# A change to a kernel

A Trainium2 kernel in Tile for eight cores. Each change is traced through the code before it is run; then its result is given, and at the end why.

## The inputs

From the reference program:

~~~python
D_MODEL = 1024
BATCH = 1
SEQ = 1024
DEPTH = 2
N_META = 16
EXPAND = 2
D_INNER = EXPAND * D_MODEL
BLOCK = 128
ROPE_THETA = 10000.0
EPS = 1e-6
NEG_INF = -1e30
MLA_HEADS = 8
MLA_Q_RANK = 384
MLA_KV_RANK = 256
MLA_NOPE = 128
MLA_ROPE = 64
MLA_QK = MLA_NOPE + MLA_ROPE
MLA_V = 128
MLA_WIDTH = MLA_HEADS * MLA_V
SWA_HEADS = 8
SWA_KV_HEADS = 2
SWA_REP = SWA_HEADS // SWA_KV_HEADS
SWA_HEAD_DIM = 128
SWA_WINDOW = 128
SWA_WIDTH = SWA_HEADS * SWA_HEAD_DIM
SWA_KV_WIDTH = SWA_KV_HEADS * SWA_HEAD_DIM
LRU_WIDTH = D_INNER
LRU_BLOCKS = 16
LRU_BLOCK_DIM = LRU_WIDTH // LRU_BLOCKS
LRU_C = 8.0
CONV_WIDTH = 4
CONV_PAD_LEFT = 2
CONV_PAD_RIGHT = 1
EVEN_SPLITS = (MLA_Q_RANK, MLA_KV_RANK, MLA_ROPE, SWA_WIDTH, SWA_KV_WIDTH, SWA_KV_WIDTH, D_INNER)
EVEN_IN = MLA_Q_RANK + MLA_KV_RANK + MLA_ROPE + SWA_WIDTH + 2 * SWA_KV_WIDTH + D_INNER
ODD_SPLITS = (LRU_WIDTH, D_INNER)
ODD_IN = LRU_WIDTH + D_INNER
N_EVEN = (DEPTH + 1) // 2
N_ODD = DEPTH // 2
~~~

The reference program's inputs, by name, type and shape, before any split over the cores:

~~~text
x: bfloat16 [1, 1024, 1024]
meta_tokens: bfloat16 [16, 1024]
norm_g: bfloat16 [2, 1024]
even_w_in: bfloat16 [1, 1024, 4288]
mla_g_q_lat: bfloat16 [1, 384]
mla_g_kv_lat: bfloat16 [1, 256]
mla_w_uq: bfloat16 [1, 384, 8, 192]
mla_w_ukv: bfloat16 [1, 256, 8, 256]
mla_g_qn: bfloat16 [1, 192]
mla_g_kn: bfloat16 [1, 192]
swa_g_qn: bfloat16 [1, 128]
swa_g_kn: bfloat16 [1, 128]
swa_sink: bfloat16 [1, 8]
even_w_out: bfloat16 [1, 2048, 1024]
odd_w_in: bfloat16 [1, 1024, 4096]
lru_conv_w: bfloat16 [1, 4, 2048]
lru_conv_b: bfloat16 [1, 2048]
lru_w_a: bfloat16 [1, 2, 16, 128, 128]
lru_b_a: bfloat16 [1, 2, 2048]
lru_w_x: bfloat16 [1, 2, 16, 128, 128]
lru_b_x: bfloat16 [1, 2, 2048]
lru_lambda: bfloat16 [1, 2, 2048]
odd_w_out: bfloat16 [1, 2048, 1024]
~~~

## The kernel

This version passes the check below. Parts that the changes do not touch are left out, as marked.

~~~python
import numpy as np
import concourse.bass as bass
from concourse import mybir
from concourse.replica_groups import PhysicalAddress, get_dma_mask_from_physical, logical_to_physical_core_id
BF = mybir.dt.bfloat16
FP = mybir.dt.float32
HF = mybir.dt.float16
ACT = mybir.ActivationFunctionType
ALU = mybir.AluOpType
AX = mybir.AxisListType
W8 = ("core_a", "core_b", "hbm")
GROUPS = [list(range(8))]
T = 1040
# ... lines 14 to 69 left out
def kernel(tc, ins, outs):
    nc = tc.nc
    import contextlib
    te, ve, se, gp, sy = nc.tensor, nc.vector, nc.scalar, nc.gpsimd, nc.sync
# ... lines 74 to 84 left out
    with contextlib.ExitStack() as es:
        cst = es.enter_context(tc.sbuf_pool(name="cst", bufs=1))
        esp = contextlib.ExitStack()
        psS = esp.enter_context(tc.tile_pool(name="psS", bufs=1, space=bass.MemoryType.PSUM))
        esa = contextlib.ExitStack()
        psA = esa.enter_context(tc.tile_pool(name="psA", bufs=1, space=bass.MemoryType.PSUM))
        def ph(shape=(128, 512), dt=FP, name="h"):
            return psA.tile(list(shape), dt, name=name, tag="h", bufs=6)
        def psw(shape, dt=FP, name="sw"):
            return psS.tile(shape, dt, name=name, tag="sw", bufs=1)
        def psm(shape, dt=FP, name="sm"):
            return psS.tile(shape, dt, name=name, tag="sm", bufs=1)
        es0 = contextlib.ExitStack()
        p0 = es0.enter_context(tc.sbuf_pool(name="p0", bufs=1))
# ... lines 99 to 101 left out
        R_, M_ = slice(0, 1024), slice(1024, 1040)
# ... lines 103 to 106 left out
        xm = p0.tile([16, 1024], BF, name="xm", tag="th", bufs=2)
        xm2 = cst.tile([2, 1024], BF, name="xm2")
        con = cst.tile([128, con_np.shape[1]], BF, name="con")
# ... lines 110 to 119 left out
        gp.memset(rows1[:], 0.0)
        sy.dma_start(out=xt[:], in_=ins["x"][0])
        se.dma_start(out=xm[:], in_=ins["meta_tokens"][:, :])
        sy.dma_start(out=con[:, 0:576], in_=con_d[:, 0:576])
        se.dma_start(out=g0b[:], in_=ins["norm_g"][0:1, :].to_broadcast([128, 1024]))
        conh0 = con[:, 0:320].bitcast(HF)
        identh, onesh, perm64 = conh0[:, 0:128], conh0[:, 128:256], conh0[:, 256:320]
        identb, onesb = con[:, 320:448], con[:, 448:576]
# ... lines 128 to 132 left out
        GQN, GQR, GKN = 0, 1, 2
# ... lines 134 to 140 left out
        for h in range(2):
            ks_ = slice(4 * h, 4 * h + 4)
            sy.dma_start(out=w_sp[:, ks_, 0:704], in_=win[:, ks_, 0:704])
# ... lines 144 to 152 left out
        wps = ph(name="wps")
# ... lines 154 to 157 left out
        def rstd(out, in_, d, tmp):
            p = in_.shape[0]
            se.activation(tmp, in_, ACT.Ln, bias=epsc[0:p, :], scale=1.0 / d)
            se.activation(out, tmp, ACT.Exp, scale=-0.5)
# ... lines 162 to 167 left out
        junk = p0.tile([128, 1024], BF, name="junk", tag="mpt", bufs=3)
        junk2 = p0.tile([16, 1024], BF, name="junk2", tag="th", bufs=2)
        se.activation(junk[:], xt[:], ACT.Square, accum_out=zst[:])
        ve.tensor_tensor(junk2[:], xm[:], xm[:], ALU.mult)
        ve.tensor_reduce(mst[:], junk2[:], AX.X, ALU.add)
        rstd(zr[:], zst[:], 1024.0, zl[:])
        rstd(mrs[:], mst[:], 1024.0, mls[:])
        zt = p0.tile([128, 1024], HF, name="zt", tag="mpt", bufs=3)
# ... lines 176 to 178 left out
        for h in range(2):
            hs_ = slice(h * 512, h * 512 + 512)
            ve.scalar_tensor_tensor(zt[:, hs_], xt[:, hs_], zr[:, 0:1], g0b[:, hs_], ALU.mult, ALU.mult)
            zp = ph([128, 4, 128], HF, name="zps")
            zps.append(zp)
            for k in range(4):
                kk = 4 * h + k
                te.transpose(zp[:, k], zt[:, kk * 128:(kk + 1) * 128], identh)
# ... lines 187 to 193 left out
        def nosync(a, b):
            tc.add_manual_dep(a.ins, b.ins.name,
                              mybir.DependencyInfo(mybir.DependencyClass.NoSync, mybir.DependencyReason.DATA),
                              reason="issue order")
        def gate_dma(trig):
            n = len(paced)
            m = gp.memset(pace[:, n:n + 1], 0.0)
# ... lines 201 to 209 left out
        zm = p0.tile([16, 1024], HF, name="zm", tag="th", bufs=2)
        ve.scalar_tensor_tensor(zm[:], xm[:], mrs[:], g0b[0:16], ALU.mult, ALU.mult)
        zpm = psw([128, 8, 16], HF, name="zpm")
        for k in range(8):
            te.transpose(zpm[:, k], zm[:, k * 128:(k + 1) * 128], identh[0:16, 0:16])
# ... lines 215 to 226 left out
        row1(GQN, ins["mla_g_qn"][:, 0:128])
# ... lines 228 to 230 left out
        row1(GKN, ins["mla_g_kn"][:, 0:128])
# ... lines 232 to 238 left out
        sy.dma_start(out=sink[:], in_=ins["swa_sink"][0:1, 0:1].to_broadcast([128, 1]))
# ... lines 240 to 243 left out
        met = p0.tile([128, 8, 16], HF, name="met")
        kp2 = p0.tile([128, 2, 144], HF, name="kp2")
        cols0 = cst.tile([128, 32], FP, name="cols0")
        rps0 = psm([128, 32], BF, name="rps0")
        te.transpose(rps0[:], rows0[:], identb[0:32, 0:32])
        ve.tensor_copy(cols0[:], rps0[:])
        lps = []
        for col, nb in ((0, 3), (384, 2)):
            lp = ph([128, nb, 144], name="lp")
# ... lines 253 to 258 left out
            se.activation(sq[:], lp[:], ACT.Square)
            lps.append(sq)
        pp = psm([64, 144], name="pp")
        for k in range(8):
            te.matmul(pp[:], w_sp[:, k, 640:704], zc[:, k], start=k == 0, stop=k == 7)
        lst = [ph((128, 144), name="lst")[:] for _ in range(2)]
        rs = p0.tile([128, 2, 144], FP, name="lrs")
        rl = p0.tile([128, 2, 144], FP, name="lrl")
        def lat_stats(i, nb, dim):
            for b in range(nb):
                te.matmul(lst[i], onesb, lps[2 * i + 1][:, b], start=b == 0, stop=b == nb - 1)
            rstd(rs[:, i], lst[i], dim, rl[:, i])
        def lat_out(i, nb, off, mb):
            lp = lps[2 * i]
            r3 = rs[:, i:i + 1]
            ve.tensor_tensor(sndA[:, off:off + nb * 128].rearrange("p (b f) -> p b f", b=nb), lp[:, :, 0:128],
                             r3[:, :, 0:128].to_broadcast([128, nb, 128]), ALU.mult)
            return ve.tensor_tensor(met[:, mb:mb + nb], lp[:, :, 128:144],
                                    r3[:, :, 128:144].to_broadcast([128, nb, 16]), ALU.mult)
        lat_stats(0, 3, 384.0)
        psq = p0.tile([64, 144], BF, name="psq")
        se.activation(psq[:], pp[:], ACT.Square)
# ... lines 281 to 284 left out
        pst = psw([128, 2, 144], name="pst")
        te.matmul(pst[:, 0], onesb[0:64, :], psq[:], start=True, stop=True)
        te.matmul(pst[0:64, 1], identh[0:64, 0:64], pab[:, 0], start=True, stop=False)
# ... lines 288 to 293 left out
        ve.tensor_copy(met[:, 5], kp2[:, 0, 128:144])
# ... lines 295 to 301 left out
        wuf = p0.tile([128, 3, 256], HF, name="wuf")
        wkf = p0.tile([128, 2, 256], HF, name="wkf")
        for k in range(2):
            gpi = gp.tensor_scalar(wkf[:, k], wukv[:, k], cols0[:, GKL + k:GKL + k + 1], 1.0, ALU.mult, ALU.mult)
            nosync(gpi, acopy)
        for k in range(3):
            gpi = gp.tensor_scalar(wuf[:, k, 0:192], wuq[:, k], cols0[:, GQL + k:GQL + k + 1], 1.0, ALU.mult, ALU.mult)
            nosync(gpi, acopy)
        gp.tensor_copy(wuf[:, :, 192:224], wuf[:, :, 160:192])
        gp.tensor_copy(wuf[:, :, 224:256], wuf[:, :, 128:160])
        gs = p0.tile([128, 2, T], HF, name="gs")
        CS = (slice(0, 512), slice(512, 1024))
        def gate(m, c, alloc, act=False):
# ... lines 315 to 317 left out
            (se.copy if act else ve.tensor_copy)(gs[:, m, CS[c]], gb[:])
        def gate_meta():
            gm = ph([128, 2, 16], name="gm")
            for m in range(2):
                for k in range(8):
                    te.matmul(gm[:, m], w_g[:, k, m], zc[:, k, 128:144], start=k == 0, stop=k == 7)
            ve.tensor_copy(gs[:, :, M_], gm[:])
        def silu(m):
            th = p0.tile([128, T], HF, name="thg", tag="th", bufs=2)
            se.activation(th[:], gs[:, m], ACT.Tanh, scale=0.5)
            ve.tensor_scalar(th[:], th[:], 1.0, 0.5, ALU.add, ALU.mult)
            ve.tensor_tensor(gs[:, m], th[:], gs[:, m], ALU.mult)
        sqq = p0.tile([128, T], BF, name="sqq", tag="th", bufs=2)
        qraw = p0.tile([128, T], HF, name="qraw", tag="qraw")
        qm = psm([128, 16], name="qm")
        for c in range(2):
            qb = ph(name="qb")
            for k in range(8):
                te.matmul(qb[:], w_q[:, k], zall[:, 4 * c:4 * c + 4, k, :], start=k == 0, stop=k == 7)
            se.activation(sqq[:, CS[c]], qb[:], ACT.Square)
            ve.tensor_scalar(qraw[:, CS[c]], qb[:], cols0[:, SGQ:SGQ + 1], None, ALU.mult)
        for k in range(8):
            te.matmul(qm[:], w_q[:, k], zc[:, k, 128:144], start=k == 0, stop=k == 7)
        se.activation(sqq[:, M_], qm[:], ACT.Square)
        ve.tensor_scalar(qraw[:, M_], qm[:], cols0[:, SGQ:SGQ + 1], None, ALU.mult)
# ... lines 343 to 356 stand in the diff
        ssq = psw([128, 9], name="ssq")
        qstats(ssq, [(sqq, 128)])
        scq = p0.tile([128, 9], FP, name="scq")
        nscq = p0.tile([128, 9], FP, name="nscq")
        qscale(nscq, scq, ssq, 128)
        cols = cst.tile([128, 64], FP, name="cols")
        rps1 = psw([128, 64], BF, name="rps1")
        te.transpose(rps1[:], rows1[:], identb[0:64, 0:64])
        ve.tensor_copy(cols[:], rps1[:])
        mm_ = psm([128, 5, 16], name="mm_")
        ksq = p0.tile([128, T], BF, name="ksq", tag="sqt", bufs=2)
        rkb = p0.tile([128, T], FP, name="rkb", tag="D")
        k1T = p0.tile([128, T], HF, name="k1T")
        k2T = p0.tile([128, T], HF, name="k2T")
        q1T = p0.tile([128, T], HF, name="q1T")
        q2T = p0.tile([128, T], HF, name="q2T")
        sq1 = p0.tile([128, T], BF, name="sq1", tag="sqt", bufs=2)
        sq2 = p0.tile([128, T], BF, name="sq2", tag="th", bufs=2)
        tmg = p0.tile([128, T], HF, name="tmg")
        t_i = gp.tensor_scalar(tmg[:], tab[:, 2], cols[:, GQR:GQR + 1], 1.0, ALU.mult, ALU.mult)
        qab = p0.tile([128, 2, T], HF, name="qab")
        for q in range(2):
            q_i = gp.tensor_tensor(qab[:, q], qraw[:], tab[:, q], ALU.mult)
            nosync(q_i, t_i)
        k1p, k2p = [], []
        for c in range(2):
            kk = ph(name="k1p")
            k1p.append(kk)
            for k in range(2):
                te.matmul(kk[:], wkf[:, k, 0:128],
                          latA[:, 4 * c:4 * c + 4, SKV + k * 128:SKV + k * 128 + 128], start=k == 0, stop=k == 1)
            se.activation(ksq[:, CS[c]], kk[:], ACT.Square)
        for k in range(2):
            te.matmul(mm_[:, 2], wkf[:, k, 0:128], met[:, 3 + k], start=k == 0, stop=k == 1)
        te.matmul(mm_[:, 3], duph, met[:, 5], start=True, stop=True)
        se.activation(ksq[:, M_], mm_[:, 2], ACT.Square)
        def uq(co, c):
            pb = ph(name="uq")
            for k in range(3):
# ... lines 396 to 404 stand in the diff
            return p_
        def q2(c):
            p_ = uq(128, c)
            ve.tensor_tensor(q2T[:, CS[c]], p_[:], tmg[:, CS[c]], ALU.mult)
            se.activation(sq2[0:64, CS[c]], p_[0:64], ACT.Square)
        q10 = q1(0)
        for c in range(2):
            rk_ = ph(name="rkp")
            te.matmul(rk_[:], onesb, ksq[:, CS[c]], start=True, stop=False)
            te.matmul(rk_[:], selh, latA[:, 4 * c:4 * c + 4, SKP:SKP + 128], start=False, stop=True)
            se.activation(rkb[:, CS[c]], rk_[:], ACT.Ln, bias=epsc[:], scale=1.0 / 192)
        te.matmul(mm_[:, 4], onesb, ksq[:, M_], start=True, stop=False)
        te.matmul(mm_[:, 4], selh, met[:, 5], start=False, stop=True)
        se.activation(rkb[:, M_], mm_[:, 4], ACT.Ln, bias=epsc[:], scale=1.0 / 192)
        se.activation(sq1[:, CS[0]], q10[:], ACT.Square)
        spl = cst.tile([128, 4], FP, name="spl")
        ab = cst.tile([128, 4], FP, name="ab")
# ... lines 422 to 427 stand in the diff
        for b in range(2):
            for k in range(8):
                te.matmul(kp[:, b], w_sp[:, k, 704 + b * 128:704 + b * 128 + 128], zc[:, k],
                          start=k == 0, stop=k == 7)
        for c in range(2):
            se.activation(rkb[:, CS[c]], rkb[:, CS[c]], ACT.Exp, scale=-0.5)
        se.activation(rkb[:, M_], rkb[:, M_], ACT.Exp, scale=-0.5)
        sqk = p0.tile([128, 2, 144], BF, name="sqk")
        se.activation(sqk[:], kp[:], ACT.Square)
        q11 = q1(1)
        kst = ph([128, 2, 144], name="kst")
        te.matmul(kst[:], onesb, sqk[:], start=True, stop=True)
        for c in range(2):
            k2 = ph(name="k2p")
            k2p.append(k2)
            te.matmul(k2[:], duph, latA[:, 4 * c:4 * c + 4, SKP:SKP + 128], start=True, stop=True)
        krs = p0.tile([128, 2, 144], FP, name="krs")
        krl = p0.tile([128, 2, 144], FP, name="krl")
        rstd(krs[:], kst[:], 128.0, krl[:])
# ... lines 447 to 452 stand in the diff
        kn_ = p0.tile([128, 2, 144], HF, name="kn_")
        ve.scalar_tensor_tensor(kn_[:], kp[:], cols0[:, SGK:SGK + 1], krs[:], ALU.mult, ALU.mult)
        kab = p0.tile([128, 2, 2, 144], HF, name="kab")
# ... lines 456 to 461 stand in the diff
        te.matmul(kro[:], permh, kab[:, 1], start=False, stop=True)
        ve.tensor_copy(sndB[:, SKS:SKS + 256].rearrange("p (b f) -> p b f", b=2), kro[:, :, 0:128])
        latB = p0.tile([128, 8, NB], HF, name="latB")
        kcopy = gate_dma(coll(latB[:], sndB[:], "s2", repeat="R p f -> S p R f"))
        for c in range(2):
            ve.tensor_tensor(k2T[:, CS[c]], k2p[c][:], rkb[:, CS[c]], ALU.mult)
        q2(1)
        vv = p0.tile([128, 9, 128], HF, name="vv")
        for t0 in (0, 4, 8):
            nt = 4 if t0 < 8 else 1
            n = 128 if t0 < 8 else 16
            vp = ph([128, 4, 128], name="vp")
            for t in range(t0, t0 + nt):
                for k in range(2):
# ... lines 476 to 495 stand in the diff
        for c in range(8):
            ld(w0[:, 2 * c:2 * c + 2], w0v[:, 2 * c:2 * c + 2], kcopy)
        w1r = cst.tile([128, 8, 4, 128], BF, name="w1r")
        w1v = ins["odd_w_in"][0].rearrange("(k p) e -> p k e", p=128)
        ld(w1r[:, :, 0:2], w1v[:, :, bass.ds(pid * 256, 256)].rearrange("p k (j f) -> p k j f", j=2), kcopy)
        ld(w1r[:, :, 2:4], w1v[:, :, bass.ds(pid * 256 + 2048, 256)].rearrange("p k (j f) -> p k j f", j=2), kcopy)
        wlr = cst.tile([128, 2, 2, 2, 128], BF, name="wlr")
        for q, nm in enumerate(("lru_w_a", "lru_w_x")):
            for d in range(2):
                ld(wlr[:, q, d], ins[nm][0, d].rearrange("j p e -> p j e"), kcopy)
        w1f = w1r.bitcast(HF) if hasattr(w1r, "bitcast") else w1r[:].bitcast(HF)
        ld(xm2[:], ins["meta_tokens"][bass.ds(pid * 2, 2), :], kcopy)
        se.preload_act_table(ACT.Tanh)
        ksT = p0.tile([128, T], HF, name="ksT")
        vsw = p0.tile([128, 8, 128], HF, name="vsw")
        vsmw = p0.tile([16, 128], HF, name="vsmw")
        def kv_swa():
            ve.tensor_copy(ksT[:, R_].rearrange("p (r f) -> p r f", r=8), latB[:, :, bass.ds(g4 * 128 + SKS, 128)])
            ve.tensor_copy(ksT[:, M_], met[:, bass.ds(g4 + 6, 1), :].rearrange("p a f -> p (a f)"))
            ve.tensor_copy(vsw[:], latB[:, :, bass.ds(g4 * 128 + SVS, 128)])
            ve.tensor_copy(vsmw[:], vsm[:, bass.ds(g4 * 128, 128)])
        nsink = p0.tile([128, 1], FP, name="nsink")
        ve.tensor_scalar(nsink[:], sink[:], -1.0, None, ALU.mult)
        ys = [cst.tile([128, 8, 130], BF, name="ys%d" % m) for m in range(2)]
        snm = p0.tile([128, 9], FP, name="snm")
        sl_ = p0.tile([128, 9], FP, name="sl_")
        gp.memset(snm[:], 0.0)
        gp.memset(sl_[:], 0.5)
# ... lines 524 to 527 left out
        gp.memset(onec[:], -1.0)
        sinkf = p0.tile([128, 1], FP, name="sinkf")
        ve.tensor_copy(sinkf[:], sink[:])
        st = {}
# ... lines 532 to 537 left out
        def swa_s(t):
# ... lines 539 to 541 left out
            sc = psw([128, 400], name="sc")
            st["sc", t] = sc
            if t == 8:
                te.matmul(sc[0:n, 0:128], qt, ksT[:, 0:128], start=True, stop=False)
                te.matmul(sc[0:n, 0:128], identb[0:16, 0:16], masks[0:16, 256:384], start=False, stop=True)
                te.matmul(sc[0:n, 128:144], qt, ksT[:, M_], start=True, stop=True)
            else:
                if 0 < t < 7:
# ... lines 550 to 552 left out
                    te.matmul(sc[:, 0:256], identb, masks[:, 0:256], start=False, stop=True)
                else:
                    kb = 1 if t == 0 else 6
                    mo = 128 if t == 0 else 0
                    te.matmul(sc[:, 128:256], qt, ksT[:, kb * 128:kb * 128 + 128], start=True, stop=False)
                    te.matmul(sc[:, 128:256], identb, masks[:, mo:mo + 128], start=False, stop=True)
                te.matmul(sc[:, 256:384], qt, ksT[:, tc0:tc0 + 128], start=True, stop=True)
                te.matmul(sc[:, 384:400], qt, ksT[:, M_], start=True, stop=True)
        def swa_max(t):
            n = 128 if t < 8 else 16
            _, lo, hi, _ = kbs_of(t)
            ve.tensor_reduce(smr[0:n, t:t + 1], st["sc", t][0:n, lo:hi], AX.X, ALU.max)
            ve.tensor_scalar(snm[0:n, t:t + 1], smr[0:n, t:t + 1], nscq[0:n, t:t + 1], nsink[0:n, :], ALU.mult, ALU.min)
        def swa_exp(t):
            n = 128 if t < 8 else 16
            _, lo, hi, _ = kbs_of(t)
            pt = p0.tile([128, 400], HF, name="spt", tag="spt", bufs=2)
            st["pt", t] = pt
            se.activation(pt[0:n, lo:hi], st["sc", t][0:n, lo:hi], ACT.Exp, bias=snm[0:n, t:t + 1],
                          scale=scq[0:n, t:t + 1], accum_out=sl_[0:n, t:t + 1])
            se.activation(ssk[0:n, t:t + 1], snm[0:n, t:t + 1], ACT.Exp, bias=sinkf[0:n, :])
        def swa_norm(t):
            n = 128 if t < 8 else 16
            _, lo, hi, _ = kbs_of(t)
            c_ = slice(t, t + 1)
            pt = st["pt", t]
            eng = gp if t < 7 else ve
            eng.tensor_tensor(slv[0:n, c_], sl_[0:n, c_], ssk[0:n, c_], ALU.add)
            if t < 7:
                gp.tensor_tensor(slv[0:n, c_], slv[0:n, c_], onec[0:n, :], ALU.pow)
            else:
                ve.reciprocal(slv[0:n, c_], slv[0:n, c_])
            eng.tensor_scalar(pt[0:n, lo:hi], pt[0:n, lo:hi], slv[0:n, c_], 1.0, ALU.mult, ALU.mult)
        def swa_tr(t):
            n = 128 if t < 8 else 16
            kbs, _, _, mcol = kbs_of(t)
            nk = len(kbs)
            pt = st["pt", t]
            ptp = psm([128, 8, 128], HF, name="ptp")
            st["ptp", t] = ptp
            for i, (co, kb) in enumerate(kbs):
                te.transpose(ptp[:, i, 0:n], pt[0:n, co:co + 128], identh[0:n, 0:n])
            te.transpose(ptp[0:16, 3, 0:n], pt[0:n, mcol:mcol + 16], identh[0:n, 0:n])
            pts = p0.tile([128, 4, 128], HF, name="pts", tag="pts", bufs=2)
            st["pts", t] = pts
            se.copy(pts[:, 0:nk, 0:n], ptp[:, 0:nk, 0:n])
            se.copy(pts[0:16, 3, 0:n], ptp[0:16, 3, 0:n])
        def swa_pv(t):
            n = 128 if t < 8 else 16
            kbs, _, _, _ = kbs_of(t)
            pts = st["pts", t]
            op_ = st["ptp", t][:, 4:6].rearrange("p a f -> p (a f)").bitcast(FP)
            for i, (co, kb) in enumerate(kbs):
                te.matmul(op_[:, 0:n], vsw[:, kb], pts[:, i, 0:n], start=i == 0, stop=False)
            te.matmul(op_[:, 0:n], vsmw[:], pts[0:16, 3, 0:n], start=False, stop=True)
            if t < 8:
                ve.tensor_tensor(ys[1][:, t, 0:128], op_[:, 0:128], gs[:, 1, t * 128:t * 128 + 128], ALU.mult)
# ... lines 610 to 634 stand in the diff
            sb_ = pbig("ms")
            st["sb", t] = sb_
            for c in range(2):
                te.matmul(sb_[0:n, CS[c]], q1T[:, ts_], k1T[:, CS[c]], start=True, stop=False)
            for c in range(2):
                te.matmul(sb_[0:n, CS[c]], q2T[:, ts_], k2T[:, CS[c]], start=False, stop=True)
        def mla_max(t):
            n = 128 if t < 8 else 16
            ve.tensor_reduce(mxr[0:n, t:t + 1], st["sb", t][0:n], AX.X, ALU.max)
            ve.scalar_tensor_tensor(nmx[0:n, t:t + 1], mxr[0:n, t:t + 1], mxm[0:n, t:t + 1], nscm[0:n, t:t + 1],
                                    ALU.max, ALU.mult)
        def mla_exp(t):
            n = 128 if t < 8 else 16
            pt = p0.tile([128, T], HF, name="mpt", tag="mpt", bufs=3)
            st["mpt", t] = pt
            se.activation(pt[0:n, R_], st["sb", t][0:n], ACT.Exp, bias=nmx[0:n, t:t + 1], scale=scm[0:n, t:t + 1],
                          accum_out=lsum[0:n, 0, t:t + 1])
            se.activation(pt[0:n, M_], sms[0:n, t], ACT.Exp, bias=nmx[0:n, t:t + 1], accum_out=lsum[0:n, 1, t:t + 1])
        def mla_tr(t):
            n = 128 if t < 8 else 16
            ts_ = slice(t * 128, t * 128 + n)
            tp = pmid([128, 8, 128], HF, name="mtp")
            for kb in range(8):
                te.transpose(tp[:, kb, 0:n], st["mpt", t][0:n, kb * 128:kb * 128 + 128], identh[0:n, 0:n])
            ve.tensor_copy(pT[:, 0:8, ts_], tp[:, :, 0:n])
        def mla_norm(t, eng):
            n = 128 if t < 8 else 16
            c_ = slice(t, t + 1)
            pt = st["mpt", t]
            eng.tensor_tensor(lsum[0:n, 2, c_], lsum[0:n, 0, c_], lsum[0:n, 1, c_], ALU.add)
            if eng is ve:
                ve.reciprocal(lsum[0:n, 2, c_], lsum[0:n, 2, c_])
# ... lines 667 to 695 stand in the diff
            k0, nk = HK[g]
            hp = hps[g]
            first = True
            for k in range(k0, k0 + nk):
                ds_ = slice(k * 128, k * 128 + 128)
                te.matmul(hp[:, k - k0, 0:128], xt[:, ds_], identb, start=first, stop=False, skip_group_check=True)
                first = False
                te.matmul(hp[:, k - k0, 128:130], xm2[:, ds_], identb[0:2, 0:2], start=False, stop=False, skip_group_check=True)
        def out_part(g, m):
            k0, nk = HK[g]
            hp = hps[g]
            for k in range(k0, k0 + nk):
                ds_ = slice(k * 128, k * 128 + 128)
                for r in range(8):
                    te.matmul(hp[:, k - k0], w0[:, m * 8 + r, ds_], yr[m][:, r],
                              start=False, stop=m == 1 and r == 7, skip_group_check=True)
        yr = [cst.tile([128, 8, 130], BF, name="yr%d" % m) for m in range(2)]
        esa.close()
        esb = contextlib.ExitStack()
        psB = esb.enter_context(tc.tile_pool(name="psB", bufs=1, space=bass.MemoryType.PSUM))
        def pbig(name):
# ... lines 717 to 734 stand in the diff
                te.matmul(vmT[:, b], w_sp[:, k, 960 + b * 128:1088 + b * 128], zc[:, k, 128:144], start=k == 0, stop=k == 7)
        vmc = p0.tile([128, 2, 16], HF, name="vmc")
        ve.tensor_copy(vmc[:], vmT[:])
        qsT = p0.tile([128, T], HF, name="qsT", tag="qraw")
        for c in range(2):
            qrb = pmid([128, 512], name="qrb")
            te.matmul(qrb[:], identh, qab[:, 0, CS[c]], start=True, stop=False)
            te.matmul(qrb[:], permh, qab[:, 1, CS[c]], start=False, stop=True)
            se.copy(qsT[:, CS[c]], qrb[:])
        qrm = pmid([128, 16], name="qrm")
        te.matmul(qrm[:], identh, qab[:, 0, M_], start=True, stop=False)
        te.matmul(qrm[:], permh, qab[:, 1, M_], start=False, stop=True)
        se.copy(qsT[:, M_], qrm[:])
        vm2 = pmid([16, 2, 128], HF, name="vm2")
        for b in range(2):
            te.transpose(vm2[:, b], vmc[:, b], identh)
# ... lines 751 to 810 stand in the diff
        for k in range(8):
            f_i = gp.tensor_scalar(w1f[:, k], w1r[:, k], colsg[:, G1 + k:G1 + k + 1], 1.0, ALU.mult, ALU.mult)
            nosync(f_i, fold_after)
        hps[2] = pmid([128, 3, 130], name="hp2")
        out_res(2)
        for g in range(3):
            out_part(g, 0)
        es0.close()
        es1 = contextlib.ExitStack()
        p1 = es1.enter_context(tc.sbuf_pool(name="p1", bufs=1))
        hT = p1.tile([128, 8, 130], FP, name="hT")
        hsq = p1.tile([128, 8, 130], BF, name="hsq")
        hss = psm([128, 130], name="hss")
        for g, (k0, nk) in enumerate(HK):
            out_part(g, 1)
            se.activation(hsq[:, k0:k0 + nk], hps[g][:, 0:nk], ACT.Square)
            ve.tensor_copy(hT[:, k0:k0 + nk], hps[g][:, 0:nk])
        for k in range(8):
            te.matmul(hss[:], onesb, hsq[:, k], start=k == 0, stop=k == 7)
        fill(22)
        hrs = p1.tile([128, 130], FP, name="hrs")
        hrl = p1.tile([128, 130], FP, name="hrl")
        rstd(hrs[:], hss[:], 1024.0, hrl[:])
        z1s = [p1.tile([128, 4, 130], HF, name="z1s%d" % h) for h in range(2)]
        z1 = [p1.tile([128, 8, 4, 130], HF, name="z1_%d" % h, tag="z1_%d" % h) for h in range(2)]
        for h in range(2):
            ve.tensor_tensor(z1s[h][:], hT[:, 4 * h:4 * h + 4], hrs[:].unsqueeze(1).to_broadcast([128, 4, 130]), ALU.mult)
# ... lines 838 to 841 left out
        h_i = gp.tensor_copy(hhi[:], hT[:, :, 0:128])
        nosync(h_i, trig_z1)
        gp.tensor_tensor(hlo[:], hT[:, :, 0:128], hhi[:], ALU.subtract)
        zgate = gp.memset(epsc2[:], 0.0)
# ... lines 846 to 852 left out
        psC = es.enter_context(tc.tile_pool(name="psC", bufs=1, space=bass.MemoryType.PSUM))
        def b3(name, slot):
            return psC.tile([128, 1536], FP, name=name, tag="b3" + slot, bufs=1)
        def m1(name, shape=(128, 512)):
            return psC.tile(list(shape), FP, name=name, tag="m1", bufs=2)
# ... lines 858 to 860 left out
        for j in range(2):
            gp.memset(us[j][:, 0:2], 0.0)
            gp.memset(us[j][:, T + 2:T + 3], 0.0)
# ... lines 864 to 881 left out
        def conv(j, mid=None):
            for c0, c1 in CH + ((1024, 1040),):
# ... lines 884 to 886 left out
                ve.tensor_scalar(xcs[j][:, c0:c1], o[:], cols[:, CB + j:CB + j + 1], None, ALU.add)
# ... lines 888 to 895 left out
        def ri_th(j, d, q):
            rb = rbs[j, d, q]
            th = p1.tile([128, T], HF, name="thl", tag="thl%d" % q, bufs=2)
# ... lines 899 to 901 left out
        def a_exp(j, d):
            sc_ = spl[:, d * 2 + j:d * 2 + j + 1]
            a = p1.tile([128, T], FP, name="a", tag="a", bufs=3)
            se.activation(a[:], ths[j, d, 0][:], ACT.Exp, bias=sc_, scale=sc_)
            as_[j, d] = [a]
        t1_i = []
        def t1_(j, d):
            th = ths[j, d, 1]
            t1 = p1.tile([128, T], HF, name="t1", tag="t1", bufs=3)
            gp.tensor_scalar(th[:], th[:], 1.0, 1.0, ALU.add, ALU.mult)
            t1_i.append(gp.tensor_tensor(t1[:], th[:], xcs[j][:], ALU.mult))
            as_[j, d, "t"] = t1
        def a_sq(j, d):
            a = as_[j, d][0]
            ve.tensor_scalar(a[:], a[:], 1.0, None, ALU.min)
            a2 = p1.tile([128, T], FP, name="a2", tag="a2", bufs=3)
            ve.tensor_tensor(a2[:], a[:], a[:], ALU.mult)
            as_[j, d].append(a2)
        def sqrt_(j, d):
            s = p1.tile([128, T], HF, name="s", tag="s", bufs=3)
            se.activation(s[:], as_[j, d][1][:], ACT.Sqrt, bias=0.0625, scale=-0.0625)
            as_[j, d].append(s)
        def scan(j, d):
            a, _, s = as_[j, d]
            bb = p1.tile([128, T], HF, name="bb", tag="bb", bufs=2)
            ve.tensor_tensor(bb[:], as_[j, d, "t"][:], s[:], ALU.mult)
            h_ = p1.tile([128, T], HF, name="h_", tag="h%d" % d, bufs=2)
# ... lines 929 to 939 left out
        def g1_th(j, c):
            th = gth[j, c] = p1.tile([128, 512], HF, name="thg", tag="thg", bufs=2)
# ... lines 942 to 946 left out
        def ysend(j):
            hs = p1.tile([128, 1024], HF, name="hs", tag="hs", bufs=1)
# ... lines 949 to 1014 left out
        for q in range(4):
            for k in range(2):
                kk = 2 * q + k
                te.matmul(fps[q][:, k * 128:k * 128 + 128], hhi[:, kk], identb, start=k == 0, stop=False, skip_group_check=True)
                te.matmul(fps[q][:, k * 128:k * 128 + 128], hlo[:, kk], identb, start=False, stop=False, skip_group_check=True)
        def fpart(q, j):
            for r in range(8):
                te.matmul(fps[q][:, 0:256], y1r[j][:, r], w2[:, 2 * r + j, q * 256:q * 256 + 256], start=False,
                          stop=j == 1 and r == 7, skip_group_check=True)
        for q in range(4):
            fpart(q, 0)
        for _ in range(14):
            te.matmul(fps[3][:, 512:1024], hhi[:, 0], w2[:, 0, 0:512], start=True, stop=True, skip_group_check=True)
        ysend(1)
        fin = p1.tile([128, 4, 256], BF, name="fin")
        fall = [p1.tile([128, 8, 256], BF, name="fall%d" % q, tag=("z1_0", "z1_1", "a2", "a2")[q],
                        bufs=(1, 1, 3, 3)[q]) for q in range(4)]
        ov = outs[0][0].rearrange("(r p) f -> p r f", p=128)
        for q in range(4):
            nosync(gp.memset(fall[q][:, 1:8], 0.0), t1_i[-1])
# ... lines 1035 to 1057 left out
~~~

## The check

Each version is built for the chip and then run in the instruction-level simulator with its race detector on. The run must end, and the outputs must be finite and agree with the reference within bounds. A version can fail by a data race, a semaphore race, a deadlock, NaN or inf, wrong values, a read of memory that it has not written, or a refusal by the build. The simulator fills memory that was never written with NaN and refuses most reads of bytes that still belong to an earlier tile. Tile gives a tile its slot at its first write; tiles of one tag take their slots in the order in which the code first writes them, while other ready work may be reordered; a deadlock over slots is found when the kernel is built. The race detector takes semaphore waits and drains, with what follows from them, as order. Queue order serves between TensorE's matmuls and transposes, except in the row-tile case below; on another engine it does not order a compute instruction's write after an earlier compute instruction's read, whatever the distance. It also counts as data races, when nothing orders them, two engines on one PSUM bank and 32-partition quadrant, reads included; two matmuls from different row tiles of one tiling mode into one bank and quadrant; and two Pool instructions in which different Q7 cores both read or both write the same 16 partitions, the cores being counted from each operand's start partition. A wait on an engine's compute instruction covers its earlier compute instructions. Most reads of SBUF or PSUM bytes last written under another tensor's name are refused, padding included.

## Change 1, to the kernel above

~~~diff
--- before.py
+++ after.py
@@ -343,14 +343,29 @@
         gate(1, 0, ph)
         gate(1, 1, ph, True)
         gate_meta()
-        def qstats(out, sqs):
-            for t in (8, 0, 1, 2, 3, 4, 5, 6, 7, 9):
+        mq = ph([128, 3, 16], name="mq")
+        def uqm(i, co):
+            for k in range(3):
+                te.matmul(mq[:, i], wuf[:, k, co:co + 128], met[:, k], start=k == 0, stop=k == 2)
+        uqm(0, 0)
+        uqm(1, 128)
+        sq8 = p0.tile([128, 2, 16], BF, name="sq8")
+        se.activation(sq8[:, 0], mq[:, 0], ACT.Square)
+        se.activation(sq8[0:64, 1], mq[0:64, 1], ACT.Square)
+        te.matmul(mq[:, 2], onesb, sq8[:, 0], start=True, stop=False)
+        te.matmul(mq[:, 2], onesb[0:64, :], sq8[0:64, 1], start=False, stop=True)
+        rs8 = p0.tile([128, 16], FP, name="rs8")
+        rl8 = p0.tile([128, 16], FP, name="rl8")
+        rstd(rs8[:], mq[:, 2], 192.0, rl8[:])
+        ve.tensor_scalar(rs8[:], rs8[:], 192.0 ** -0.5, None, ALU.mult)
+        def qstats(out, sqs, tiles=(8, 0, 1, 2, 3, 4, 5, 6, 7, 9)):
+            for t in tiles:
                 n, c, lo = (128, 8, 0) if t == 8 else (16, 8, 1024) if t == 9 else (128, t, t * 128)
                 for i, (s_, pr) in enumerate(sqs):
                     te.matmul(out[0:n, c:c + 1], s_[0:pr, lo:lo + n], onesb[0:pr, 0:1],
                               start=i == 0, stop=i == len(sqs) - 1)
         def qscale(nsc, sc, ss, d):
-            tmp = p0.tile([128, 9], FP, name="qsl", tag="qsl", bufs=2)
+            tmp = p0.tile(list(ss.shape), FP, name="qsl", tag="qsl", bufs=2)
             rstd(sc[:], ss[:], float(d), tmp[:])
             ve.tensor_scalar(nsc[:], sc[:], -float(d) ** -0.5, None, ALU.mult)
             ve.tensor_scalar(sc[:], sc[:], float(d) ** -0.5, None, ALU.mult)
@@ -396,9 +411,6 @@
                 te.matmul(pb[:], wuf[:, k, co:co + 128],
                           latA[:, 4 * c:4 * c + 4, k * 128:k * 128 + 128], start=k == 0, stop=k == 2)
             return pb
-        def uqm(i, co):
-            for k in range(3):
-                te.matmul(mq[:, i], wuf[:, k, co:co + 128], met[:, k], start=k == 0, stop=k == 2)
         def q1(c):
             p_ = uq(0, c)
             ve.tensor_scalar(q1T[:, CS[c]], p_[:], cols[:, GQN:GQN + 1], None, ALU.mult)
@@ -422,6 +434,9 @@
         bh = cst.tile([128, 8], FP, name="bh")
         ve.tensor_scalar(spl[:], cols[:, LAM:LAM + 4], -1.0, None, ALU.mult)
         ve.tensor_tensor(ab[:], spl[:], cols[:, LAM:LAM + 4], ALU.max)
+        ve.scalar_tensor_tensor(q1T[:, M_], mq[:, 0], cols[:, GQN:GQN + 1], rs8[:], ALU.mult, ALU.mult)
+        q8b = p0.tile([128, 16], FP, name="q8b")
+        ve.tensor_tensor(q8b[:], mq[:, 1], rs8[:], ALU.mult)
         se.activation(ab[:], ab[:], ACT.Exp, scale=-1.0)
         se.activation(ab[:], ab[:], ACT.Ln, bias=1.0)
         kp = psw([128, 2, 144], name="kp")
@@ -447,6 +462,8 @@
         se.activation(sq1[:, CS[1]], q11[:], ACT.Square)
         for c in range(2):
             ve.scalar_tensor_tensor(k1T[:, CS[c]], k1p[c][:], cols[:, GKN:GKN + 1], rkb[:, CS[c]], ALU.mult, ALU.mult)
+        ve.scalar_tensor_tensor(k1T[:, M_], mm_[:, 2], cols[:, GKN:GKN + 1], rkb[:, M_], ALU.mult, ALU.mult)
+        ve.tensor_tensor(k2T[:, M_], mm_[:, 3], rkb[:, M_], ALU.mult)
         np1 = ph([128, 256], name="np1")
         for k in range(8):
             te.matmul(np1[:], zc[:, k, 0:128], w_sp[:, k, 960:1216], start=k == 0, stop=k == 7)
@@ -456,6 +473,7 @@
         for q in range(2):
             ve.tensor_tensor(kab[:, q], kn_[:], town[:, q:q + 1, :].to_broadcast([128, 2, 144]), ALU.mult)
         se.copy(sndB[:, SVS:SVS + 256], np1[:])
+        ve.tensor_tensor(q2T[:, M_], q8b[:], tmg[:, M_], ALU.mult)
         q2(0)
         kro = psw([128, 2, 144], name="kro")
         te.matmul(kro[:], identh, kab[:, 0], start=True, stop=False)
@@ -476,20 +494,11 @@
                     lt = latA[:, t, SKV + k * 128:SKV + k * 128 + 128] if t < 8 else met[:, 3 + k]
                     te.matmul(vp[0:n, t - t0], lt, wkf[:, k, 128:256], start=k == 0, stop=k == 1)
             se.copy(vv[0:n, t0:t0 + nt], vp[0:n, 0:nt])
-        mq = ph([128, 2, 16], name="mq")
-        ve.scalar_tensor_tensor(k1T[:, M_], mm_[:, 2], cols[:, GKN:GKN + 1], rkb[:, M_], ALU.mult, ALU.mult)
-        ve.tensor_tensor(k2T[:, M_], mm_[:, 3], rkb[:, M_], ALU.mult)
-        uqm(0, 0)
-        uqm(1, 128)
-        se.activation(sq1[:, M_], mq[:, 0], ACT.Square)
-        se.activation(sq2[0:64, M_], mq[0:64, 1], ACT.Square)
-        ve.tensor_scalar(q1T[:, M_], mq[:, 0], cols[:, GQN:GQN + 1], None, ALU.mult)
-        ve.tensor_tensor(q2T[:, M_], mq[:, 1], tmg[:, M_], ALU.mult)
         ve.tensor_copy(met[:, 6:8], kro[:, :, 128:144])
-        ssm = ph([128, 9], name="ssm")
-        qstats(ssm, [(sq1, 128), (sq2, 64)])
-        scm = p0.tile([128, 9], FP, name="scm")
-        nscm = p0.tile([128, 9], FP, name="nscm")
+        ssm = ph([128, 8], name="ssm")
+        qstats(ssm, [(sq1, 128), (sq2, 64)], range(8))
+        scm = p0.tile([128, 8], FP, name="scm")
+        nscm = p0.tile([128, 8], FP, name="nscm")
         qscale(nscm, scm, ssm, 192)
         w0 = cst.tile([128, 16, 1024], BF, name="w0")
         w0v = ins["even_w_out"][0].rearrange("(k p) f -> p k f", p=128)
@@ -610,25 +619,60 @@
             else:
                 ve.tensor_tensor(ys[1][:, :, 128:130], op_[:, 0:16].rearrange("p (s f) -> p s f", s=8),
                                  gs[:, 1, M_].rearrange("p (s f) -> p s f", s=8), ALU.mult)
-        sms = p0.tile([128, 9, 16], FP, name="sms")
-        mxm = p0.tile([128, 9], FP, name="mxm")
-        mxr = p0.tile([128, 9], FP, name="mxr")
-        nmx = p0.tile([128, 9], FP, name="nmx")
-        lsum = p0.tile([128, 3, 9], FP, name="lsum")
+        sms = p0.tile([128, 8, 16], FP, name="sms")
+        mxm = p0.tile([128, 8], FP, name="mxm")
+        mxr = p0.tile([128, 8], FP, name="mxr")
+        nmx = p0.tile([128, 8], FP, name="nmx")
+        lsum = p0.tile([128, 3, 8], FP, name="lsum")
         pT = p0.tile([128, 9, T], HF, name="pT", tag="A")
         gp.memset(nmx[:], 0.0)
         gp.memset(lsum[:], 0.5)
         def mla_meta():
-            smm = pmid([128, 9, 16], name="smm")
-            for t in range(9):
-                n = 128 if t < 8 else 16
-                te.matmul(smm[0:n, t], q1T[:, t * 128:t * 128 + n], k1T[:, M_], start=True, stop=False)
-                te.matmul(smm[0:n, t], q2T[:, t * 128:t * 128 + n], k2T[:, M_], start=False, stop=True)
-            gp.memset(sms[:], 0.0)
-            ve.tensor_copy(sms[:, 0:8], smm[:, 0:8])
-            ve.tensor_copy(sms[0:16, 8], smm[0:16, 8])
-            ve.tensor_reduce(mxm[:], sms[:], AX.X, ALU.max)
-            ve.tensor_tensor(sms[:], sms[:], scm[:].unsqueeze(2).to_broadcast([128, 9, 16]), ALU.mult)
+            smm = pmid([128, 8, 16], name="smm")
+            for t in range(8):
+                te.matmul(smm[:, t], q1T[:, t * 128:t * 128 + 128], k1T[:, M_], start=True, stop=False)
+                te.matmul(smm[:, t], q2T[:, t * 128:t * 128 + 128], k2T[:, M_], start=False, stop=True)
+            ve.tensor_reduce(mxm[:], smm[:], AX.X, ALU.max)
+            ve.tensor_tensor(sms[:], smm[:], scm[:].unsqueeze(2).to_broadcast([128, 8, 16]), ALU.mult)
+        m8 = {}
+        def m8_s():
+            t8 = m8["t"] = psm([128, 512], name="t8")
+            s8 = m8["s"] = t8[:, 0:144].rearrange("p (b f) -> p b f", b=9)
+            for kb in range(9):
+                ks_, n = (slice(kb * 128, kb * 128 + 128), 128) if kb < 8 else (M_, 16)
+                te.matmul(s8[0:n, kb], k1T[:, ks_], q1T[:, M_], start=True, stop=False, skip_group_check=True)
+                te.matmul(s8[0:n, kb], k2T[:, ks_], q2T[:, M_], start=False, stop=True, skip_group_check=True)
+        def m8_max():
+            r8 = p0.tile([128, 16], BF, name="r8")
+            ve.tensor_reduce(r8[:], m8["s"][:, 0:8].rearrange("p b f -> p f b"), AX.X, ALU.max)
+            ve.tensor_tensor(r8[0:16], r8[0:16], m8["s"][0:16, 8], ALU.max)
+            rt = m8["t"][:, 160:224].bitcast(BF)
+            te.transpose(rt[0:16, :], r8[:], identb)
+            x8 = p0.tile([16, 1], FP, name="x8")
+            ve.tensor_reduce(x8[:], rt[0:16, :], AX.X, ALU.max)
+            d8 = p0.tile([16, 16], BF, name="d8")
+            ve.tensor_scalar(d8[:], identb[0:16, 0:16], x8[:], -1.0, ALU.mult, ALU.mult)
+            te.matmul(m8["s"][:, 0:8], onesb[0:16, :], d8[:].unsqueeze(1).to_broadcast([16, 8, 16]),
+                      start=False, stop=True, skip_group_check=True)
+            te.matmul(m8["s"][0:16, 8], onesb[0:16, 0:16], d8[:], start=False, stop=True, skip_group_check=True)
+        def m8_exp():
+            se.activation(pT[:, 0:8, M_], m8["s"][:, 0:8], ACT.Exp)
+            se.activation(pT[0:16, 8, M_], m8["s"][0:16, 8], ACT.Exp)
+        def m8_pv():
+            o8 = m8["t"][:, 256:288].rearrange("p (b f) -> p b f", b=2)
+            for kb in range(9):
+                n = 128 if kb < 8 else 16
+                te.matmul(o8[:, 0], vv[0:n, kb], pT[0:n, kb, M_], start=kb == 0, stop=kb == 8, skip_group_check=True)
+            for kb in range(9):
+                n = 128 if kb < 8 else 16
+                te.matmul(o8[:, 1], onesb[0:n, :], pT[0:n, kb, M_], start=kb == 0, stop=kb == 8, skip_group_check=True)
+            l8 = p0.tile([128, 16], FP, name="l8")
+            ve.reciprocal(l8[:], o8[:, 1])
+            y8 = m8["y"] = p0.tile([128, 16], FP, name="y8")
+            ve.tensor_tensor(y8[:], o8[:, 0], l8[:], ALU.mult)
+        def m8_y():
+            ve.tensor_tensor(ys[0][:, :, 128:130], m8["y"][:].rearrange("p (s f) -> p s f", s=8),
+                             gs[:, 0, M_].rearrange("p (s f) -> p s f", s=8), ALU.mult)
         def mla_s(t):
             n = 128 if t < 8 else 16
             ts_ = slice(t * 128, t * 128 + n)
@@ -667,29 +711,20 @@
             else:
                 gp.tensor_tensor(lsum[0:n, 2, c_], lsum[0:n, 2, c_], onec[0:n, :], ALU.pow)
             eng.tensor_scalar(pt[0:n], pt[0:n], lsum[0:n, 2, c_], 1.0, ALU.mult, ALU.mult)
-        def grp(t0):
-            return (16, 1) if t0 == 8 else (128, 2)
         def grp_b(t0):
-            n, nt = grp(t0)
-            cs_ = slice(t0 * 128, t0 * 128 + n * nt)
+            cs_ = slice(t0 * 128, t0 * 128 + 256)
             tpm = pmid([16, 4, 128], HF, name="tpm")
-            for t in range(t0, t0 + nt):
-                te.transpose(tpm[:, t - t0, 0:n], st["mpt", t][0:n, M_], identh[0:n, 0:n])
-            ve.tensor_copy(pT[0:16, 8, cs_].rearrange("p (a f) -> p a f", a=nt), tpm[:, 0:nt, 0:n])
+            for t in range(t0, t0 + 2):
+                te.transpose(tpm[:, t - t0], st["mpt", t][:, M_], identh)
+            ve.tensor_copy(pT[0:16, 8, cs_].rearrange("p (a f) -> p a f", a=2), tpm[:, 0:2])
         def grp_c(t0):
-            n, nt = grp(t0)
-            w = n * nt
-            cs_ = slice(t0 * 128, t0 * 128 + w)
+            cs_ = slice(t0 * 128, t0 * 128 + 256)
             op_ = pmid([128, 256], name="opm")
             for kb in range(8):
-                te.matmul(op_[:, 0:w], vv[:, kb], pT[:, kb, cs_], start=kb == 0, stop=False)
-            te.matmul(op_[:, 0:w], vv[0:16, 8], pT[0:16, 8, cs_], start=False, stop=True)
-            if t0 < 8:
-                ve.tensor_tensor(ys[0][:, t0:t0 + nt, 0:128], op_[:, 0:w].rearrange("p (s f) -> p s f", s=nt),
-                                 gs[:, 0, cs_].rearrange("p (s f) -> p s f", s=nt), ALU.mult)
-            else:
-                ve.tensor_tensor(ys[0][:, :, 128:130], op_[:, 0:16].rearrange("p (s f) -> p s f", s=8),
-                                 gs[:, 0, M_].rearrange("p (s f) -> p s f", s=8), ALU.mult)
+                te.matmul(op_[:], vv[:, kb], pT[:, kb, cs_], start=kb == 0, stop=False)
+            te.matmul(op_[:], vv[0:16, 8], pT[0:16, 8, cs_], start=False, stop=True)
+            ve.tensor_tensor(ys[0][:, t0:t0 + 2, 0:128], op_[:].rearrange("p (s f) -> p s f", s=2),
+                             gs[:, 0, cs_].rearrange("p (s f) -> p s f", s=2), ALU.mult)
         hps = [None] * 3
         HK = ((0, 3), (3, 3), (6, 2))
         def out_res(g):
@@ -717,18 +752,20 @@
             return psB.tile([128, 1024], FP, name=name, tag="big", bufs=2)
         def pmid(shape, dt=FP, name="mid"):
             return psB.tile(shape, dt, name=name, tag="mid", bufs=2)
-        order = [8, 0, 1, 2, 3, 4, 5, 6, 7]
         hpb = []
         def fill(n):
             for _ in range(n):
                 te.matmul(hpb[-1][:, 512:1024], w0[:, 0, 0:128], w0[:, 0, 0:512], start=True, stop=True)
         mla_meta()
-        mla_s(8)
-        mla_max(8)
         mla_s(0)
+        m8_s()
+        mla_max(0)
+        mla_s(1)
         silu(1)
-        mla_max(0)
-        mla_exp(8)
+        mla_exp(0)
+        m8_max()
+        mla_max(1)
+        m8_exp()
         vmT = pmid([128, 2, 16], name="vmT")
         for b in range(2):
             for k in range(8):
@@ -751,60 +788,57 @@
         vsm = p0.tile([16, 256], HF, name="vsm")
         ve.tensor_copy(vsm[:].rearrange("p (b f) -> p b f", b=2), vm2[:])
         colsg = cst.tile([128, 16], FP, name="colsg")
-        rpsg = psm([128, 16], BF, name="rpsg")
+        rpsg = psw([128, 16], BF, name="rpsg")
         te.transpose(rpsg[:], rowsg[:], identb[0:16, 0:16])
         ve.tensor_copy(colsg[:], rpsg[:])
-        mla_norm(8, ve)
+        mla_norm(0, ve)
         kv_swa()
+        m8_pv()
         ve.scalar_tensor_tensor(spl[:], spl[:], 0.0, ab[:], ALU.max, ALU.add)
         ve.tensor_scalar(spl[:], spl[:], -4.0, None, ALU.mult)
         ve.tensor_scalar(bh[:], cols[:, BA:BA + 8], 0.5, None, ALU.mult)
         cdg = cst.tile([128, 8, 128], HF, name="cdg")
         for i in range(8):
             gp.tensor_scalar(cdg[:, i], identh, cols[:, CW + i:CW + i + 1], 1.0, ALU.mult, ALU.mult)
-        for i in range(11):
-            t = order[i] if i < 9 else None
-            a, b = i - 1, i - 2
-            if 0 <= a < 9:
+        for i in range(10):
+            a, b = i, i - 1
+            if a < 9:
                 swa_s(a)
                 swa_max(a)
-            if i < 8:
-                mla_exp(order[i + 1])
+            if i < 7:
+                mla_exp(i + 1)
             if i == 2:
                 silu(0)
+                m8_y()
+            if i < 6:
+                mla_s(i + 2)
+                mla_max(i + 2)
             if i < 7:
-                mla_s(order[i + 2])
-                mla_max(order[i + 2])
-            if i < 8:
-                mla_norm(order[i + 1], gp if i < 7 else ve)
-            if 0 <= a < 9:
+                mla_norm(i + 1, gp if i < 6 else ve)
+            if a < 9:
                 swa_exp(a)
                 swa_norm(a)
-            if i < 9:
-                mla_tr(t)
-            if i == 10:
+            if i < 8:
+                mla_tr(i)
+            if i == 9:
                 fill(2)
-            if 0 <= b < 9:
+            if b >= 0:
                 swa_tr(b)
-            if i in (8, 9):
+            if i in (7, 8):
                 hpb.append(pbig("hp"))
-                hps[i - 8] = hpb[i - 8][:, 0:390].rearrange("p (k f) -> p k f", k=3)
-                out_res(i - 8)
-            if i >= 8:
+                hps[i - 7] = hpb[i - 7][:, 0:390].rearrange("p (k f) -> p k f", k=3)
+                out_res(i - 7)
+            if i >= 7:
                 fill(2)
             if i < 2:
                 gate(0, i, pmid)
-            if i == 0:
-                grp_b(8)
-            elif i == 4:
-                grp_c(8)
-            if i in (2, 4, 6, 8):
-                grp_b(t - 1)
-            elif i in (3, 5, 7, 9):
-                grp_c(i - 3)
-            if i == 9:
+            if i in (1, 3, 5, 7):
+                grp_b(i - 1)
+            elif i in (2, 4, 6, 8):
+                grp_c(i - 2)
+            if i == 8:
                 coll(yr[0][:], ys[0][:], "s1", rearrange="R p S f -> S p R f")
-            if 0 <= b < 9:
+            if b >= 0:
                 swa_pv(b)
         fold_after = coll(yr[1][:], ys[1][:], "s0", rearrange="R p S f -> S p R f")
         se.preload_act_table_set(LNEXP)
~~~

### Trace

1. Hunks in order.
 - Meta-query stats move up: new `mq` [128,3,16] (PSUM tag "h"), `sq8`, `rs8`, `rl8`. `qstats` gains `tiles`, and `qsl` takes its shape from `ss`.
 - `uqm` moves. `q1T[:, M_]` and `q8b` are written beside `ab`.
 - `k1T[:, M_]`, `k2T[:, M_]` and `q2T[:, M_]` are written earlier.
 - `ssm`, `scm`, `nscm` shrink to 8 columns, and `sms` through `lsum` likewise.
 - Tile 8 leaves the MLA loop for `m8_s/max/exp/pv/y`, on one PSUM tile `t8` (tag "sm").
 - `grp_b`/`grp_c` lose the t0=8 case. `rpsg` moves to tag "sw". The main loop has 10 trips.

2. Slots of "h" (6). Does the earlier `mq` starve the tag? First writes run `mq`, `k1p` twice, `q10`, `rk_` twice: six live tiles. `q11` is next. `mq`'s last readers, the `q1T[:, M_]` and `q8b` writes, stand before it in the code and need only `cols` and `rs8`. The two `Ln` reads free `rk_`, and `Square` on `q10` frees that slot. Then `k1p` twice, `q11`, `kst` and `k2p` twice make six; `np1` follows the `rstd` on `kst` and the `k1T` writes. No cycle.

3. Are the values in `mq` sound? Group 0 stops before group 1 starts, and a start clears bits, not data. `mq[:, 2]` sums `sq8[:, 0]` over 128 rows and `sq8[0:64, 1]` over 64, both written. `rs8` becomes rsqrt(mean+eps)·192^-0.5 on every partition, so it may scale `q1T[:, M_]` and `q8b` columnwise. Each VectorE instruction there has one PSUM tensor. The maths holds.

4. Moved reads. `k1T[:, M_]` reads `rkb[:, M_]` after its `Exp`, and `mm_[:, 2]`, complete by then. `q2T[:, M_]` reads `q8b` and `tmg`, both written. `sq1[:, M_]` and `sq2[:, M_]` lose their writes; `qstats(ssm, ..., range(8))` reads only up to column 1023. Columns 0 to 7 of `ssm` all get written. Nothing unwritten is read.

5. Tags "sm" and "sw". "sm": `mm_` is last read by the `k1T`/`k2T` writes, then `t8`, then `ptp` from i=1, after `m8_pv`. "sw": `kro` ends at `met[:, 6:8]`, then `rpsg`, then `sc` of trip 0. Order of first writes matches order of release.

6. Loop by hand.
 - Before it: `mla_s(0)`, `mla_s(1)`, `mla_exp(0)` and `mla_norm(0, ve)`.
 - Trip 0: exp(1), s(2) into the "big" slot that exp(0) freed, tr(0), gate.
 - Trip 1: exp(2) takes the third "mpt" slot; tr(1), `grp_b(0)` frees two.
 - Trip 4: exp(5), s(6), tr(4), `grp_c(2)`.
 - Trip 6: exp(7), tr(6), `grp_c(4)`.
 - Trip 7: tr(7), `grp_b(6)`, first `hp`; both "big" slots are free once exp(6) and exp(7) have read them.
 - Trip 8: `grp_c(6)`, then `coll` on `ys[0]`, whose meta columns came from `m8_y` at i=2 after `silu(0)`.
 - Trip 9: swa 8 finishes. Every tile is covered.

7. `pT` now takes its "A" slot at `m8_exp`, earlier than at the first `mla_tr`. The earlier holder of that tag is in lines left out. If it is read by the `vmT` or `qrb` matmuls, the first write waits for those, and none of them needs `pT`. No cycle follows from the printed lines.

8. `m8_s` and the written-bits. `t8` is 512 fp32 columns, one bank; `s8[:, kb]` holds columns 16kb to 16kb+15. For each kb the k1T matmul has `start=True`. By the Trainium skill on PSUM, that clears the bits of the whole 2 KiB bank in the quadrants written, not only its own 16 columns.
 - kb=0: clear, set 0–15; k2T adds. Sum right.
 - kb=1: clears 0–15 too, sets 16–31; k2T adds. Data of kb=0 stays.
 - kb=7: clears all four quadrants, leaves set only 112–127.
 - kb=8, 16 rows: clears quadrant 0, leaves set only 128–143 there.
 At the end the scores are right, but the bits of kb 0 to 6 are clear everywhere, and those of kb 7 in quadrant 0.

9. `m8_max`: does it depend on those bits? The reduce and transpose read data only. `te.transpose(rt[0:16, :], r8[:], identb)` is a 2-byte transpose into the same bank; the PSUM page says it clears the bits as a first matmul does, here in quadrant 0, so kb=8's bits go as well. Then `te.matmul(m8["s"][:, 0:8], onesb[0:16, :], ..., start=False, ...)` is meant to add −max to the scores. Where the bit is clear a matmul without start overwrites. So kb 0 to 6 become plain −max, kb 7 does in quadrant 0, and kb 8 does. Only kb 7 on partitions 32–127, 96 keys of 1040, keeps s − max.

10. Is bank-wide clearing relied on elsewhere? `out_res` starts only its first matmul (`start=first`), and the later columns' first matmuls use `start=False`, correct only if that one start cleared their bits. The same mechanism defeats `m8_max`. `skip_group_check=True` silences any group complaint.

11. What follows: `m8_exp` writes exp(−max) for 944 keys, finite; `m8_pv` divides by its sum, positive. No NaN. Attention of the 16 meta queries is nearly uniform, hence wrong. It goes into `ys[0][:, :, 128:130]`, then the meta columns of the hidden state, and reaches the real tokens only through the second layer's conv and scan. Size at the output depends on inputs and bounds not printed.

12. Other operands. `x8` reads bf16 PSUM, legal. `d8` is diag(−max). `r8` is bf16, but max accumulates nothing. In `m8_pv` the second start clears bits, not `o8[:, 0]`. Engines sharing `t8`'s bank are serialised by tile dependencies.

13. Weighing: slots, order and reads close. The one fault, certain on every schedule, is the lost accumulation in `m8_max`, giving finite wrong meta rows. The forecast is wrong values; the doubt is whether an error on 16 meta tokens stays within the bounds.

Verdict before the run: it gives wrong values (chance of passing: 30 in 100).

### Result

The version produced NaN or inf.

~~~text
concourse.bass_interp.WorkerFailure: Worker process crashed during simulation: 6 (exit code 1)
Worker 6 raised bass_rust.NonfiniteError: l8_853 has 1920 nonfinite elements, 93.75%
~~~

## Trying a fix

Steps 8 and 9 found it. `l8_853` fails in 1920 = 128 × 15 elements, so 15 queries likely sum to zero: overwritten scores underflow in fp16 `pT`, and the reciprocal is infinite. Needed: one clearing start in `m8_s`, and the transpose `rt` in another bank.

~~~diff
--- before.py
+++ after.py
@@ -641,5 +641,5 @@
             for kb in range(9):
                 ks_, n = (slice(kb * 128, kb * 128 + 128), 128) if kb < 8 else (M_, 16)
-                te.matmul(s8[0:n, kb], k1T[:, ks_], q1T[:, M_], start=True, stop=False, skip_group_check=True)
+                te.matmul(s8[0:n, kb], k1T[:, ks_], q1T[:, M_], start=kb == 0, stop=False, skip_group_check=True)
                 te.matmul(s8[0:n, kb], k2T[:, ks_], q2T[:, M_], start=False, stop=True, skip_group_check=True)
         def m8_max():
@@ -647,5 +647,5 @@
             ve.tensor_reduce(r8[:], m8["s"][:, 0:8].rearrange("p b f -> p f b"), AX.X, ALU.max)
             ve.tensor_tensor(r8[0:16], r8[0:16], m8["s"][0:16, 8], ALU.max)
-            rt = m8["t"][:, 160:224].bitcast(BF)
+            rt = psw([16, 128], BF, name="rt8")
             te.transpose(rt[0:16, :], r8[:], identb)
             x8 = p0.tile([16, 1], FP, name="x8")
~~~

The first start clears the bank in all quadrants; later scores overwrite clear bits, set them, and keep them until −max is added. The largest key then gives about 1, so no sum is zero. `rt8` takes the single "sw" slot between `kro` and `rpsg`, in code order, with its reader `x8` ahead of `rpsg`. The remaining risks are a race or value fault that the early stop hid, and an underflow explanation that rests on unprinted inputs. Chance of passing: 79 in 100.

The patched version passed the check.

The run confirms that the patched version ends without a race and with values in bounds; it was not run on a chip. It does not prove that underflow made the zero sums, nor does it test either hunk alone. The patch cures the fault. It keeps the change whole, and gives up only a free "sw" slot: `rpsg` now waits for the read of `rt8` into `x8`.

## Why change 1 failed

The Trainium skill's PSUM page decides the case: a first matmul clears the written-bits of its whole 2 KiB bank in the quadrants written, a 2-byte transpose does the same, and a later matmul without start overwrites where a bit is clear. Before the change tile 8's maximum entered as `bias=nmx[0:n, t:t + 1]` of the `Exp`, so no matmul had to add to finished scores. On a chip the same scores would be overwritten by minus the maximum: the page measured both clearing rules on trn2. Whether inf also appears there was not run.

The trace in hindsight. Steps 8 to 10 reached the cause. Step 11 went wrong: "exp(−max) for 944 keys, finite; `m8_pv` divides by its sum, positive. No NaN." It assumed that a positive exponential stays positive once stored. `pT = p0.tile([128, 9, T], HF, name="pT", tag="A")` is fp16, where a value below about 2^-25, which takes a maximum above about 17, rounds to zero; where exp(−max) is stored in place of exp(s − max), no term is fixed near 1. The 96 keys that kept s − max add nothing to the sum either if all their scores lie more than about 17 below the maximum. With the subtraction intact, as in the patched version, the largest key gives about exp(0), and that keeps the sum read by `ve.reciprocal(l8[:], o8[:, 1])` off zero. The printed lines do not give the score sizes, so they showed division by zero as a risk to weigh, not as certain. The finite wrong values in step 13 rest on the same assumption. "Nearly uniform" attention in step 11 was unsupported too: it needs a nonzero sum, and it ignores that the 96 keys keep weights that depend on their scores.

To carry over. When a later matmul without start must add onto several groups in one PSUM bank, check that no later start or 2-byte transpose in that bank and their quadrants clears their bits. When a softmax's scores are overwritten by minus their maximum, check the stored dtype for a denominator that underflows to zero before forecasting finite values.
